# A change to a kernel

A Trainium2 kernel in raw Bass. Each change is traced through the code before it is run; then its result is given, and at the end why.

## The inputs

From the reference program:

~~~python
D_MODEL = 1024
BATCH = 1
SEQ = 512
DEPTH = 1
N_MEM = 256
CONV_CH = D_MODEL
CONV_WIDTH = 31
N_HEADS = 8
HEAD_DIM = D_MODEL // N_HEADS
ATTN_W = N_HEADS * HEAD_DIM
IDX_HEADS = 8
IDX_DIM = 64
TOPK_MAX = 256
Q_BLOCK = 128
X_HEADS = 4
X_HEAD_DIM = 128
X_W = X_HEADS * X_HEAD_DIM
D_FF = 4 * D_MODEL
EPS = 1e-6
IN_SIZES = (CONV_CH, CONV_CH, ATTN_W, ATTN_W, ATTN_W, IDX_HEADS * IDX_DIM, IDX_DIM, IDX_HEADS, D_MODEL, D_MODEL)
IN_WIDTH = sum(IN_SIZES)
ML_HEADS = 4
ML_QK = 64
ML_V = 128
ML_CONV = 4
ML_CHUNK = 64
MLA_HEADS = 8
MLA_NOPE = 64
MLA_ROPE = 32
MLA_V = 64
MLA_Q_RANK = 256
MLA_KV_RANK = 128
ROPE_THETA = 10000.0
D_FF_2 = 4 * D_MODEL
ML_WIDTH = ML_HEADS * ML_V
MLA_WIDTH = MLA_HEADS * MLA_V
MIX_WIDTH = ML_WIDTH + MLA_WIDTH
QK_COLS = 2 * ML_HEADS * ML_QK
GATE_COLS = 2 * ML_HEADS
IN_WIDTH_2 = QK_COLS + 2 * ML_WIDTH + GATE_COLS + MLA_Q_RANK + MLA_KV_RANK + MLA_ROPE
_drawn_inputs = setup_inputs
def setup_inputs(seed=0):
    out = dict(first_inputs(seed))
    for name, value in second_inputs(seed + 1).items():
        if name != "x":
            out[name + "_2"] = value
    return out
def setup_inputs(seed=0):
    import zlib
    import numpy as np
    out = dict(_drawn_inputs(seed))
    spreads = {}
    factors = {'norm_mix_g': 3.359,
     'b_gate': 8.0,
     'conv_ln_g': 5.128,
     'conv_ln_b': 5.342,
     'norm_x_g': 8.0,
     'norm_mem_g': 8.0,
     'conv_b_2': 15.195,
     'q_norm_2': 7.379,
     'kv_norm_2': 2.695,
     'norm_ffn_g': 4.187,
     'ml_head_norm_2': 7.511}
    for name, (base, spread) in spreads.items():
        noise = np.random.default_rng([zlib.crc32(name.encode()), seed]).standard_normal(out[name].shape)
        drawn = base * np.exp(spread * noise) if base else spread * noise
        out[name] = jnp.asarray(drawn.astype(out[name].dtype))
    for name, factor in factors.items():
        out[name] = (out[name] * factor).astype(out[name].dtype)
    return out
~~~

## The kernel

This version passes the check below. Parts that the changes do not touch are left out, as marked.

~~~python
from contextlib import ExitStack
import numpy as np
import concourse.bass as bass
from concourse import mybir
ALU = mybir.AluOpType
ACT = mybir.ActivationFunctionType
AX = mybir.AxisListType
F32 = mybir.dt.float32
F32R = mybir.dt.float32r
I32 = mybir.dt.int32
P = 128
D = 1024
KB = D // P
T = 512
# ... lines 15 to 22 left out
IDX_DIM = 64
# ... lines 24 to 44 left out
CH = {}
_n = 0
for _name, _count in STAGES:
    CH[_name] = _n
# ... lines 49 to 86 left out
gains_ready gate_step gated gates_done gates_late gates_turned gcols_done hg_hi hg_ready ki_split kr_moved
kv_keys_done kv_odd kv_values_done late_landed ln_added ln_hi ln_inv ln_root ln_scaled ln_silu ln_squared ln_sum
logits_ready mean2 mem_added mem_scaled mem_squared mix_added mix_hi mix_ready ml_conv ml_decay ml_den ml_diag
# ... lines 90 to 100 left out
BESIDE_DONE = {2: 0, 4: 1, 6: 2, 9: 3, 15: 4, 21: 5, 27: 6}
BESIDE_BANK = 7
CONV_AT = {0: 0, 5: 1}
SILU_AT = {4: (0, 2), 10: (1, 3)}
KEYS_AT = {0: (1,), 4: (2, 3), 8: (4, 5), 10: (6, 7)}
GATES_AT = 1
EARLY_GATES = 13
CONV_LATE = 2
CONV_EARLY = KB - CONV_LATE
TAPS_A_UNIT = 2
LN_ADD_AT = {4: 1, 8: 2, 12: 3, 16: 4, 20: 5, 24: 6, 31: 7}
LN_VAR_AFTER = 2
MEM_SCALE_AT = 26
def program(nc, stream, xT, memT, cols_in, consts_in, pos_in, out):
    with ExitStack() as ctx:
        def sem(name):
            return ctx.enter_context(nc.semaphore(name))
        def at(name, shape, offset, dt=F32):
            return nc.alloc_sbuf_tensor_at(name, shape, dt, offset=offset)
        W0, A0, B0, C0 = 2048, 34816, 67584, 101376
        G0, H0, QK0, BIAS0, KX0, TMP0, CON0 = 134144, 166912, 183296, 191488, 199680, 207872, 220160
        w_hi = at("w_hi", [P, RING, 1024], W0, F32R)
        w_raw = at("w_raw", [P, RING, 1024], W0 + 16384)
        w_lo = at("w_lo", [P, RING, 1024], W0 + 16384, F32R)
        a_hi = at("a_hi", [P, KB, T], A0, F32R)
        a_lo = at("a_lo", [P, KB, T], A0 + 16384, F32R)
        b_hi = at("b_hi", [P, KB, T], B0, F32R)
        b_lo = at("b_lo", [P, KB, T], B0 + 17408, F32R)
        c_hi = at("c_hi", [P, KB, T], C0, F32R)
        c_lo = at("c_lo", [P, KB, T], C0 + 16384, F32R)
        conv_in = at("conv_in", [P, KB, PAD + T], B0)
        conv_io = at("conv_io", [P, KB, T], B0 + 17408)
        gate_c = at("gate_c", [P, KB, T], G0)
        gate_a = at("gate_a", [P, KB, T], G0 + 16384)
        res = at("res", [P, KB, T], H0)
        values = at("values", [P, TB, D], H0)
        qT = at("qT", [P, 2, T], QK0)
        kT = at("kT", [P, 2, T], QK0 + 4096)
        rstd = at("rstd", [P, T], QK0)
        ssq = at("ssq", [P, T], QK0 + 2048)
        sq = at("sq", [P, 2, T], QK0 + 4096)
        bias = at("bias", [P, TB, T], BIAS0)
        kxT = at("kxT", [P, XH, M], KX0)
        vx = at("vx", [P, MB, XH * P], KX0 + 4096)
        probs = at("probs", [P, 2, T], TMP0 + 4096)
        probsT = at("probsT", [P, 2, T], TMP0 + 8192)
        cols = at("cols", [P, NCOLS], CON0)
        consts = at("consts", [P, NCONST], CON0 + 1792)
        small0 = CON0 + 1792 + NCONST * 4
        top8 = at("top8", [P, 3, 8], small0)
        wiT = at("wiT", [P, TB, IDX_HEADS], small0 + 96)
        rowmax = at("rowmax", [P, 2], small0 + 224)
        negmax = at("negmax", [P, 2], small0 + 256)
        rowsum = at("rowsum", [P, 2], small0 + 288)
        rowinv = at("rowinv", [P, 4], small0 + 320)
        g2g = at("g2g", [P, KB], small0 + 352)
        rtcol = at("rtcol", [P, TB], small0 + 448)
        gcols = at("gcols", [P, 2, TB, ML_HEADS], small0 + 2528)
        fcols = at("fcols", [P, TB, ML_HEADS], small0 + 2656)
        mcol = at("mcol", [P, 4, TB], small0 + 2720)
        ncol = at("ncol", [P, TB], small0 + 2784)
        spread = at("spread", [P, TB, P], TMP0 + 8192)
        x_raw = at("x_raw", [P, KB, T], G0)
        xu_hi = at("xu_hi", [P, KB, T], C0, F32R)
        xu_lo = at("xu_lo", [P, KB, T], C0 + 16384, F32R)
        mem_raw = at("mem_raw", [P, KB, M], G0 + 16384)
        mem_sq = at("mem_sq", [P, KB, M], G0 + 24576)
        mem_hi = at("mem_hi", [P, KB, M], B0 + 17408, F32R)
        mem_lo = at("mem_lo", [P, KB, M], B0 + 25600, F32R)
        mem_rstd = at("mem_rstd", [P, M + MB], TMP0)
# ... lines 171 to 177 stand in the diff
        ln_rstd = at("ln_rstd", [P, T], small0 + 480)
        ln_sq = at("ln_sq", [P, KB, T], B0)
        qxT = at("qxT", [P, XH, T], G0)
        xo_hi = at("xo_hi", [P, XH, T], C0, F32R)
        xo_lo = at("xo_lo", [P, XH, T], C0 + 16384, F32R)
        ff_t = at("ff_t", [P, 2, T], TMP0)
        ff_f = at("ff_f", [P, 2, T], TMP0 + 4096)
        ssq_g = at("ssq_g", [P, T], TMP0 + 8192)
        sq_g = at("sq_g", [P, T], TMP0 + 10240)
        cq_sq = at("cq_sq", [P, 3, T], TMP0)
        cq_rstd = at("cq_rstd", [P, 2, T], TMP0 + 6144)
        cq = at("cq", [P, 3, T], C0)
        cn_hi = at("cn_hi", [P, 3, T], TMP0, F32R)
        cn_lo = at("cn_lo", [P, 3, T], C0 + 24576, F32R)
        ogate = at("ogate", [P, ML_HEADS, T], C0 + 16384)
        qk_in = at("qk_in", [P, 4, ML_TAPS - 1 + T], G0)
        qk_ml = at("qk_ml", [P, 4, T], G0 + 8256)
        q_ml = [at(f"q_ml{h}", [P, T], o) for h, o in enumerate((G0, G0 + 4128, G0 + 2080, G0 + 6208))]
        v_ml = at("v_ml", [P, TB, ML_HEADS, ML_V + 1], G0 + 16448)
        v_mla = [at(f"v_mla{i}", [P, TB // 2, MLA_HEADS * MLA_V], o) for i, o in enumerate((B0 + 22528, G0 + 24704))]
        qh = at("qh", [P, MLA_HEADS, T], BIAS0)
        kh = at("kh", [P, MLA_HEADS, T], C0)
        gt = at("gt", [P, 6, T], B0)
        ropet = at("ropet", [P, 2, T], G0 + 24704)
        angle = at("angle", [P, 2, T], G0)
        rot = at("rot", [P, 2, T], B0 + 22528)
        krT = at("krT", [P, T], B0 + 26624)
        posi = at("posi", [P, T], G0 + 4096, I32)
        qrot = at("qrot", [P, 2, T], B0 + 28672)
        sT = at("sT", [P, 2, T], TMP0)
        decay = at("decay", [P, 2, T], B0 + 12288)
        negm_diag = at("negm_diag", [P, TB, P], B0 + 16384)
        mrow = at("mrow", [P, T], B0 + 18432)
        ml_square = at("ml_square", [P, T], B0 + 20480)
        ml_rows = at("ml_rows", [P, TB, P], C0 + 24576)
        hml = at("hml", [P, 2, T], QK0 + 4096)
        mix_hi = [a_hi[:, k, :] for k in range(KB)]
        mix_lo = [a_lo[:, k, :] for k in range(KB)]
        for k, hi, lo in ((4, B0 + 28672, B0 + 30720), (0, B0 + 2048, B0 + 4096), (5, C0 + 26624, C0 + 28672),
                          (6, C0 + 30720, B0 + 10240), (1, G0 + 28800, B0 + 26624)):
            mix_hi[k] = at(f"mix_hi{k}", [P, T], hi, F32R)[:, :]
            mix_lo[k] = at(f"mix_lo{k}", [P, T], lo, F32R)[:, :]
        o_rows = [at(f"o_rows{p}", [P, TB, P], o) for p, o in enumerate((C0 + 26624, C0, C0 + 4096, C0 + 8192))]
        mixed = at("mixed", [P, KB, T], C0)
        ffy = at("ffy", [P, KB, T], C0 + 16384)
        y_out = at("y_out", [P, KB, T], G0)
        m_rows = nc.dram_tensor("m_rows", [ML_HEADS, T], F32, kind="Internal").ap()
        def col(name, i=0, n=1, p0=0, p1=P):
            return cols[p0:p1, COL[name] + i:COL[name] + i + n]
        def con(name, n, i=0, p0=0, p1=P):
            return consts[p0:p1, CON[name] + i:CON[name] + i + n]
        ident = con("ident", P)
        ones = con("ones", P)
        eps = con("misc", 1, EPS_COL)
        ps = [ctx.enter_context(nc.psum_tensor(f"bank{i}", [P, 512], F32)) for i in range(8)]
        STAT = 4
        raw_landed = [sem(f"raw_landed{i}") for i in range(RING)]
        w_hi_done = sem("w_hi_done")
        w_lo_done = sem("w_lo_done")
        chunk_done = sem("chunk_done")
        evac_act = sem("evac_act")
        evac_dve = sem("evac_dve")
        cols_landed = sem("cols_landed")
        consts_landed = sem("consts_landed")
        mem_landed = sem("mem_landed")
        x_landed = [sem(f"x_landed{i}") for i in range(RING)]
        x_again = sem("x_landed_again")
        out_landed = sem("out_landed")
        sems = {n: sem(n) for n in SEMAPHORES.split()}
        block = ctx.enter_context(nc.Block())
# ... lines 248 to 276 left out
        def _(sp):
            for j, pieces in enumerate(((0, 1), (2,), (3,), ())):
# ... lines 279 to 283 left out
            with sp.Fori(1, CHUNKS // RING) as i:
                for j in range(RING):
                    sp.wait_ge(chunk_done, RING * i + j - (RING - 1))
# ... lines 287 to 297 left out
        def _(pool):
            nc.gpsimd.memset(conv_in[:, :, 0:PAD], 0.0).then_inc(sems["pad_zeroed"], 1)
            def remainder(c, j):
                pool.wait_ge(w_hi_done, c + 1)
                nc.gpsimd.tensor_tensor(w_lo[:, j, :], w_raw[:, j, :], w_hi[:, j, :].bitcast(F32),
                                        ALU.subtract).then_inc(w_lo_done, 1)
            last = CH["FF2"] // RING
            mix = CH["WO"] // RING
            spare = slice(NOPE + ROPE, P)
# ... lines 307 to 333 left out
            def ml_lo(h):
# ... lines 335 to 337 left out
                nc.gpsimd.tensor_tensor(mix_lo[h], hml[:, h % 2, :], mix_hi[h].bitcast(F32), ALU.subtract
# ... lines 339 to 371 left out
        def _(pe):
            def mm(o, l, r, start=True, stop=True):
                return nc.tensor.matmul(o, l, r, start=start, stop=stop)
            def three(o, wh, wl, xh, xl, start, stop):
                mm(o, wh, xh, start, False)
                mm(o, wh, xl, False, False)
                return mm(o, wl, xh, False, stop)
# ... lines 379 to 383 left out
            def chunk(c, slot, o, bank, hi, lo, width=T, ready=None, base=0, first=None, ks=range(KB)):
# ... lines 385 to 388 left out
                for k in ks:
                    if ready is not None:
                        pe.wait_ge(ready, base + k + 1)
                    m = three(ps[bank][:, 0:width], w_slot(w_hi, slot, k), w_slot(w_lo, slot, k),
                              hi[:, k, 0:width], lo[:, k, 0:width], k == 0, k == KB - 1)
                if ks[-1] == KB - 1:
                    m.then_inc(chunk_done, 1)
# ... lines 396 to 406 left out
            def token_major(c0, o0, blocks, hi, lo, ready=None, base=0, beside=None):
                for t in range(RING):
# ... lines 409 to 412 left out
                    for b in range(blocks):
                        if t == 0:
                            bank_free(o0 + b)
                        for kk in range(2):
# ... lines 417 to 422 left out
                            mm(o, xh, wh, k == 0, False)
                            mm(o, xh, wl, False, False)
                            m = mm(o, xl, wh, False, k == KB - 1)
                        if t == RING - 1 and b < blocks - 1:
                            m.then_inc(sems["rows_done"], 1)
                    m.then_inc(chunk_done, 1)
            def stat(n, bank, parts, width=T):
                for k, (s, v, part) in enumerate(parts):
                    if s is not None:
                        pe.wait_ge(s, v)
                    m = mm(ps[bank][:, 0:width], ones, part, k == 0, k == len(parts) - 1)
                m.then_inc(sems["stat_ready"], 1)
            def token_scales(squares, src, n, part=None, last=None):
                if part in (None, 0):
# ... lines 437 to 439 left out
                    for tb in range(TB):
                        b = slice(tb * P, (tb + 1) * P)
                        m = mm(ps[STAT][:, tb:tb + 1], src[:, b], ones[:, 0:1], True, last is None)
                        if last is not None:
                            m = mm(ps[STAT][:, tb:tb + 1], last[1][:, b], ones[:, 0:1], False, True)
                    m.then_inc(sems["stat_ready"], 1)
                if part in (None, 1):
                    pe.wait_ge(sems["spread_done"], n)
                    for tb in range(TB):
                        m = mm(ps[5][:, tb * P:(tb + 1) * P], ones, spread[:, tb, :])
                    m.then_inc(sems["scales_ready"], 1)
            def attend(G0, n_heads, score, value, hook=None):
# ... lines 452 to 457 left out
                def turn(n):
# ... lines 459 to 462 left out
                    for kb in range(keys_of(G, qb) // P):
                        r = slice(kb * P, (kb + 1) * P)
                        m = nc.tensor.transpose(turned_bank(U)[:, r], probs[:, U % 2, r], ident)
                    m.then_inc(sems["pT_ready"], 1)
                def values_out(n):
                    U, G, qb = 4 * G0 + n, G0 + n // 4, n % 4
                    pe.wait_ge(sems["pT_copied"], U + 1)
                    if qb == 0 and G > 0:
                        pe.wait_ge(sems["o_ready"], G)
                    nk = keys_of(G, qb) // P
                    for kb in range(nk):
                        m = mm(out_of(G)[0][:, qb * P:(qb + 1) * P], value(G, kb),
                               probsT[:, U % 2, kb * P:(kb + 1) * P], kb == 0, kb == nk - 1)
                    m.then_inc(sems["pv_done"], 1)
                scores(0)
                scores(1)
                for n in range(n_units):
                    if n + 2 < n_units:
                        scores(n + 2)
                    if hook is not None:
                        hook(n)
                    turn(n)
                    if n >= 1:
                        values_out(n - 1)
                values_out(n_units - 1)
            def x_scales(part, when):
                def beside(t):
                    if t == when:
                        if part == 0:
                            pe.wait_ge(consts_landed, 16)
                        token_scales((sems["squares_added"], KB - 1), x_sq[:, 0, :], 1, part)
                return beside
            token_major(CH["V"], O["V"], TB, xu_hi, xu_lo, sems["start_ready"], 0, x_scales(0, 3))
            token_major(CH["V"] + 4, O["V"] + 4, TB, xu_hi, xu_lo, beside=x_scales(1, 0))
            stage("QI", 4, a_hi, a_lo, T, sems["start_ready"], KB)
            pe.wait_ge(sems["qi_split"], 2)
            stage("KI", 1, a_hi, a_lo)
            pe.wait_ge(sems["mem_added"], 3)
            mm(ps[4][:, 0:M], ones, mem_sq[:, 0, :])
            for b in range(MB):
                m = mm(ps[4][:, M + b:M + b + 1], mem_sq[:, 0, b * P:(b + 1) * P], ones[:, 0:1])
            m.then_inc(sems["stat_ready"], 1)
            pe.wait_ge(evac_act, O["KI"] + 1)
            pe.wait_ge(sems["stat_root"], 1)
            for tb in range(TB):
                m = nc.tensor.transpose(ps[5][:, tb * IDX_HEADS:(tb + 1) * IDX_HEADS],
                                        wi_rows[0:IDX_HEADS, tb * P:(tb + 1) * P],
                                        ident[0:IDX_HEADS, 0:IDX_HEADS])
            m.then_inc(sems["wi_turned"], 1)
            def mem_keys(j, part):
                c, o = CH["MK"] + j, O["MK"] + j
                ks = (range(0, 3), range(3, 6), range(6, 8))[part]
                chunk(c, c % RING, o, o % RING, mem_hi, mem_lo, M, sems["start_ready"] if j == 0 else None, 2 * KB,
                      ks=ks)
            def mem_values(t, b):
                c, o = CH["MV"] + t, O["MV"] + b
                if b == 0:
                    pe.wait_ge(w_lo_done, c + 1)
                if t == 0:
                    bank_free(o)
                for kk in range(2):
                    k = 2 * t + kk
                    xh, xl = mem_hi[:, k, b * P:(b + 1) * P], mem_lo[:, k, b * P:(b + 1) * P]
                    wh, wl = w_slot(w_hi, c % RING, kk, T), w_slot(w_lo, c % RING, kk, T)
                    mm(ps[o % RING][:, :], xh, wh, k == 0, False)
                    mm(ps[o % RING][:, :], xh, wl, False, False)
                    m = mm(ps[o % RING][:, :], xl, wh, False, k == KB - 1)
                if t == RING - 1 and b < MB - 1:
                    m.then_inc(sems["rows_done"], 1)
                elif b == MB - 1:
# ... lines 533 to 547 stand in the diff
                    mem_values(n // 3 - 4, n % 3)
            stage("C", 16, a_hi, a_lo)
            stage("G", EARLY_GATES // RING * RING, a_hi, a_lo)
            for j in range(EARLY_GATES // RING * RING, EARLY_GATES):
                chunk(CH["G"] + j, (CH["G"] + j) % RING, O["G"] + j, (O["G"] + j) % RING, a_hi, a_lo)
            def qk_chunk(n, ks=range(KB)):
                c, o = CH["ATT"] + n, O["ATT"] + n
                if ks[0] == 0:
                    pe.wait_ge(evac_act, o - 1 if n >= 2 else O["ATT"])
                chunk(c, c % RING, None, n % 2, a_hi, a_lo, ks=ks)
            def dsa_score(G, qb, o):
                pe.wait_ge(evac_act, O["ATT"] + 2 * G + 2)
                return mm(o, qT[:, G % 2, qb * P:(qb + 1) * P], kT[:, G % 2, 0:(qb + 1) * P])
            def dsa_hook(n):
                filler, ks = (n - 2) // 2, range(4 * (n % 2), 4 * (n % 2) + 4)
                if filler >= 0:
                    qk_chunk(4 + filler, ks)
            for n in range(4):
                qk_chunk(n)
            pe.wait_ge(sems["conv_done"], CONV_EARLY)
            attend(DSA_G, HEADS, dsa_score,
                   lambda G, kb: values[:, kb, G * P:(G + 1) * P], dsa_hook)
            def ln_total(n):
                pe.wait_ge(sems["ln_added"], (KB - 1) * n)
                mm(ps[STAT][:, :], ones, ln_rstd[:, :]).then_inc(sems["ln_sum"], 1)
            pe.wait_ge(evac_act, DVE_FROM)
            ln_total(1)
            for j in range(KB):
                c, o = CH["AO"] + j, O["AO"] + j
                chunk(c, c % RING, o, o % RING, c_hi, c_lo, ready=sems["o_ready"] if j == 0 else None)
                if j == LN_VAR_AFTER:
                    ln_total(2)
            stage("CO", KB, b_hi, b_lo, ready=sems["convact_ready"])
            stage("MX", KB, a_hi, a_lo, ready=sems["mix_ready"])
            def xq_chunk(h, ks=range(KB)):
                if ks[0] == 0:
                    last = O["QX"] + (h - RING if h < XH - 1 else 0)
                    pe.wait_ge(evac_dve, last + 1 - DVE_FROM)
                chunk(CH["QX"] + h, (CH["QX"] + h) % RING, None, (3, 0, 1, 3)[h], b_hi, b_lo,
                      ready=sems["hg_ready"] if h == 0 else None, ks=ks)
            def x_hook(n):
                if n in X_FILLED:
                    quarter = 2 * 4 + X_FILLED.index(n)
                    xq_chunk(quarter // 4, range(2 * (quarter % 4), 2 * (quarter % 4) + 2))
            xq_chunk(0)
            stat(2, STAT, [(sems["ssq_added"], KB, ssq[:, :])])
            xq_chunk(1)
            def x_score(G, qb, o):
                h = G - X_G
                pe.wait_ge(evac_dve, O["QX"] + h + 1 - DVE_FROM)
                if h == 0 and qb < 2:
                    pe.wait_ge(sems["stat_root"], 3)
                return mm(o, qxT[:, h, qb * P:(qb + 1) * P], kxT[:, h, :])
            attend(X_G, XH, x_score, lambda G, kb: vx[:, kb, (G - X_G) * P:(G - X_G + 1) * P], x_hook)
            for j in range(XH):
                c = CH["OX"] + j
                pe.wait_ge(w_lo_done, c + 1)
                for r in range(2):
                    o = O["OX"] + 2 * j + r
                    bank_free(o)
                    for k in range(XH):
                        if j == 0 and r == 0:
                            pe.wait_ge(sems["o_ready"], X_G + k + 1)
                        m = three(ps[o % RING][:, :], w_slot(w_hi, c % RING, r * XH + k),
                                  w_slot(w_lo, c % RING, r * XH + k), xo_hi[:, k, :], xo_lo[:, k, :],
                                  k == 0, k == XH - 1)
                    if r == 0:
                        m.then_inc(sems["ox_first"], 1)
                m.then_inc(chunk_done, 1)
            def feed_forward(name, s, hset, norm):
# ... lines 618 to 649 left out
            for t in range(2):
# ... lines 651 to 663 left out
                m.then_inc(chunk_done, 1)
# ... lines 665 to 673 left out
            for j in range(TB):
# ... lines 675 to 679 left out
                m.then_inc(chunk_done if j == TB - 1 else sems["kv_values_done"], 1)
            chunk(CH["OA"], CH["OA"] % RING, O["OA"], O["OA"] % RING, a_hi, a_lo)
            def turn_gates():
                pe.wait_ge(evac_dve, O["VM"] - DVE_FROM)
                pe.wait_ge(sems["gates_done"], 1)
                for tb in range(TB):
                    for i, row in enumerate((0, 3)):
# ... lines 687 to 690 left out
            def values_step(tb, k):
# ... lines 692 to 696 left out
                bank = ps[BESIDE_BANK][:, :]
                xh, xl = a_hi[:, k, tb * P:(tb + 1) * P], a_lo[:, k, tb * P:(tb + 1) * P]
                wh, wl = w_slot(w_hi, c % RING, k % 2, T), w_slot(w_lo, c % RING, k % 2, T)
                mm(bank, xh, wh, k == 0, False)
                mm(bank, xh, wl, False, False)
                m = mm(bank, xl, wh, False, k == KB - 1)
                if tb == TB - 1 and k % 2 == 1:
                    m.then_inc(chunk_done, 1)
# ... lines 705 to 720 left out
            def ml_step(h, st):
                if 3 <= st < 3 + TB:
# ... lines 723 to 729 left out
                    mm(shared[:, 0:T - jb * P], qk_ml[:, 2 + h // 2, jb * P:(jb + 1) * P],
                       q_ml[h][:, jb * P:T]).then_inc(sems["ml_s"], 1)
                if 4 <= st < 4 + TB:
# ... lines 733 to 741 left out
                    for qb in range(jb, TB):
                        m = mm(ml_block(qb, ML_V + 1), part[:, (qb - jb) * P:(qb - jb + 1) * P], v_ml[:, jb, h, :],
# ... lines 744 to 756 left out
            def mla_score(G, qb, o):
# ... lines 758 to 761 left out
                return mm(o, qh[:, h, qb * P:(qb + 1) * P], kh[:, h, 0:(qb + 1) * P])
# ... lines 763 to 767 left out
            def latent_turn(n):
                pe.wait_ge(sems["p_ready"], U0 + n + 1)
                pe.wait_ge(sems["pT_copied"], U0 + n)
                for kb in range(n % 4 + 1):
                    r = slice(kb * P, (kb + 1) * P)
                    m = nc.tensor.transpose(ps[6][:, r], probs[:, n % 2, r], ident)
                m.then_inc(sems["pT_ready"], 1)
            def latent_values(n):
# ... lines 776 to 781 left out
                for kb in range(nk):
                    m = mm(ps[2][:, 0:MLA_V], probsT[:, n % 2, kb * P:(kb + 1) * P],
# ... lines 784 to 804 left out
            def wo_step(j, i):
# ... lines 806 to 820 left out
                if i == KB - 1:
                    m.then_inc(chunk_done, 1)
# ... lines 823 to 831 left out
            def norm_pre_mlp(k):
                pe.wait_ge(sems["res_sq"], 4 * KB + k + 1)
                mm(ps[STAT][:, :], ones, sq[:, k % 2, :], k == 0, k == KB - 1).then_inc(sems["post_summed"], 1)
# ... lines 835 to 838 left out
        def _(act):
            A = nc.scalar
            rounded = [0]
            def round_chunk(c, slot, turn):
                act.wait_ge(raw_landed[slot], 16 * turn)
                if not isinstance(c, int) or c >= RING:
                    act.wait_ge(chunk_done, c - (RING - 1))
# ... lines 846 to 851 left out
            def root(n, dst, bank, scale, width=T, sums=None):
# ... lines 853 to 856 left out
                A.activation(dst, ps[bank][:, 0:width], ACT.Sqrt, bias=eps, scale=scale).then_inc(sems["stat_root"], 1)
            def empty(c, o, dst, rows=slice(0, P), width=T, row_block=None):
                if row_block is None:
                    act.wait_ge(chunk_done, c + 1)
# ... lines 861 to 863 left out
            def attend(G0, n_heads, hook=None, after=None):
                n_units = 4 * n_heads
                def exps(n):
# ... lines 867 to 870 left out
                    r = slice(0, keys_of(G, qb))
                    A.activation(probs[:, U % 2, r], ps[4 + U % 2][:, r], ACT.Exp, bias=negmax[:, U % 2:U % 2 + 1],
                                 scale=-1.0, accum_out=rowsum[:, U % 2:U % 2 + 1]).then_inc(sems["p_ready"], 1)
                def turned(n):
# ... lines 875 to 878 left out
                    r = slice(0, keys_of(G, qb))
# ... lines 880 to 913 left out
            def values_out(half):
                for b in range(TB):
                    if b < TB - 1:
                        act.wait_ge(sems["rows_done"], half * (TB - 1) + b + 1)
                    else:
                        act.wait_ge(chunk_done, CH["V"] + 4 * half + 4)
# ... lines 920 to 938 left out
            low, high = slice(0, IDX_DIM), slice(IDX_DIM, 2 * IDX_DIM)
            for j in range(4):
                round_to(CH["QI"] + j)
                act.wait_ge(chunk_done, CH["QI"] + j + 1)
                bank = ps[(O["QI"] + j) % RING]
                A.copy(qi_parts[low, 2 * j, :], bank[low, :])
                A.copy(qi_parts[high, 2 * j + 1, :], bank[high, :]).then_inc(evac_act, 1)
            round_to(CH["KI"])
            act.wait_ge(chunk_done, CH["KI"] + 1)
            bank = ps[O["KI"] % RING]
            A.copy(ki_hi[low, :], bank[low, :])
            A.copy(ki_hi[high, :], bank[low, :])
            A.mul(wi_rows[0:IDX_HEADS, :], bank[IDX_DIM:IDX_DIM + IDX_HEADS, :],
                  float(IDX_HEADS) ** -0.5).then_inc(evac_act, 1)
            for n in range(3 * IDX_HEADS):
                qb = 1 + n // IDX_HEADS
                act.wait_ge(sems["logits_ready"], n + 1)
                if n >= 2:
                    act.wait_ge(sems["score_added"], n - 1)
                A.activation(relu[:, n % 2, 0:(qb + 1) * P], ps[6 + n % 2][:, 0:(qb + 1) * P], ACT.Relu,
                             scale=float(IDX_DIM) ** -0.5).then_inc(sems["relu_ready"], 1)
# ... lines 960 to 968 left out
            for j in range(16):
                c, o = CH["C"] + j, O["C"] + j
                round_to(c)
                act.wait_ge(chunk_done, c + 1)
# ... lines 973 to 976 left out
            for j in range(EARLY_GATES):
                c, o = CH["G"] + j, O["G"] + j
                round_to(c)
                act.wait_ge(chunk_done, c + 1)
                gate = (gate_c if j < KB else gate_a)[:, j % KB, :]
                A.activation(gate, ps[o % RING][:, :], ACT.Sigmoid, bias=col("b_gate", j)).then_inc(evac_act, 1)
            def empty_qk(n):
                c = CH["ATT"] + n
                round_to(c)
                act.wait_ge(chunk_done, c + 1)
# ... lines 987 to 1093 left out
            rr = slice(NOPE, NOPE + ROPE)
# ... lines 1095 to 1113 left out
            g4 = slice(0, ML_HEADS)
# ... lines 1115 to 1138 left out
            for t in range(2):
# ... lines 1140 to 1143 left out
                act.wait_ge(chunk_done, c + 1)
# ... lines 1145 to 1157 left out
            def ml_step(h, st):
# ... lines 1159 to 1186 left out
                if st == 11:
                    act.wait_ge(sems["ml_gated"], h + 1)
                    if h == 2:
                        act.wait_ge(chunk_done, CH["WO"])
                    A.copy(mix_hi[h], hml[:, h % 2, :]).then_inc(sems["ml_hi"], 1)
            cast_at = {9: CH["VM"] + 2, 10: CH["VM"] + 3, 11: CH["OM"], 16: CH["OM"] + 1, 22: CH["OM"] + 2, 28: CH["WO"]}
            def ml_hook(n):
# ... lines 1194 to 1203 left out
                for i, j in enumerate(SILU_AT.get(n, ())):
# ... lines 1205 to 1209 left out
                    for e in range(2):
                        r = slice(ML_QK * e, ML_QK * e + ML_QK)
# ... lines 1212 to 1215 left out
            def latent_exps(n):
# ... lines 1217 to 1219 left out
                r = slice(0, (n % 4 + 1) * P)
                A.activation(probs[:, n % 2, r], ps[4 + n % 2][:, r], ACT.Exp, bias=negmax[:, n % 2:n % 2 + 1],
                             scale=-1.0, accum_out=rowsum[:, n % 2:n % 2 + 1]).then_inc(sems["p_ready"], 1)
            def latent_turned(n):
                act.wait_ge(sems["pT_ready"], U0 + n + 1)
                act.wait_ge(sems["pv_done"], U0 + n - 1)
                r = slice(0, (n % 4 + 1) * P)
                A.copy(probsT[:, n % 2, r], ps[6][:, r]).then_inc(sems["pT_copied"], 1)
            def pair_hi(p):
                act.wait_ge(sems["o_turned"], p + 1)
                if p == MLA_HEADS // 2 - 1:
                    act.wait_ge(chunk_done, CH["WO"])
# ... lines 1232 to 1244 left out
            for j in range(KB):
# ... lines 1246 to 1248 left out
                else:
                    act.wait_ge(chunk_done, CH["WO"] + j + 1)
# ... lines 1251 to 1261 left out
        def _(dve):
# ... lines 1263 to 1277 left out
            def out_lo(G):
                o, hi, lo = out_of(G)
                dve.wait_ge(sems["o_hi"], G + 1)
                V.tensor_tensor(lo, o, hi.bitcast(F32), ALU.subtract).then_inc(sems["o_ready"], 1)
            def attend(G0, n_heads, hook=None):
                n_units = 4 * n_heads
                def mask(n):
                    U, G, qb = 4 * G0 + n, G0 + n // 4, n % 4
                    b = U % 2
                    dve.wait_ge(sems["s_ready"], U + 1)
                    if U >= 2:
                        dve.wait_ge(sems["p_ready"], U - 1)
                    r = slice(0, keys_of(G, qb))
                    o = ps[4 + b][:, r]
                    V.tensor_tensor_reduce(o, o, bias_of(G, qb), -scale_of(G), -TAKEN,
                                           ALU.add, ALU.min, negmax[:, b:b + 1]).then_inc(sems["s_masked"], 1)
                def normalise(n):
                    U, G, qb = 4 * G0 + n, G0 + n // 4, n % 4
                    b = U % 2
                    dve.wait_ge(sems["p_ready"], U + 1)
                    p = probs[:, b, 0:keys_of(G, qb)]
                    V.reciprocal(rowinv[:, b:b + 1], rowsum[:, b:b + 1]).then_inc(sems["p_inv"], 1)
                    dve.wait_ge(sems["p_inv"], U + 1)
                    V.tensor_scalar(p, p, rowinv[:, b:b + 1], None, ALU.mult).then_inc(sems["p_scaled"], 1)
                mask(0)
                mask(1)
                for n in range(n_units):
                    normalise(n)
                    if n + 2 < n_units:
                        mask(n + 2)
                    if hook is not None:
                        hook(n)
                    if n % 4 == 0 and n >= 4:
                        out_lo(G0 + n // 4 - 1)
                out_lo(G0 + n_heads - 1)
            def split_x(k):
                dve.wait_ge(sems["start_hi"], KB + k + 1)
                V.tensor_tensor(a_lo[:, k, :], x_raw[:, k, :], a_hi[:, k, :].bitcast(F32), ALU.subtract
                                ).then_inc(sems["start_ready"], 1)
            def add_start(k):
                dve.wait_ge(sems["squares"], k + 1)
                if k >= 2:
                    dve.wait_ge(sems["squares_added"], k - 1)
                V.tensor_tensor(x_sq[:, 0, :], x_sq[:, 0, :], x_sq[:, k, :], ALU.add).then_inc(sems["squares_added"], 1)
            dve.wait_ge(cols_landed, 16)
            V.tensor_tensor(g2g[:, :], col("norm_final_g", 0, KB), col("norm_pre_mix_2", 0, KB), ALU.mult
                            ).then_inc(sems["gains_ready"], 1)
            for k in range(KB):
                dve.wait_ge(sems["start_hi"], k + 1)
                V.scalar_tensor_tensor(out=xu_lo[:, k, :], in0=x_raw[:, k, :], scalar=col("norm_mix_g", k),
                                       in1=xu_hi[:, k, :].bitcast(F32), op0=ALU.mult, op1=ALU.subtract
                                       ).then_inc(sems["start_ready"], 1)
                if k >= 3 and k % 2 == 1:
                    for i in range(max(k - 3, 1), k - 1):
                        add_start(i)
            for i in range(KB - 2, KB):
                add_start(i)
            dve.wait_ge(consts_landed, 16)
            token_scales(0, 1)
            for k in range(KB):
                V.scalar_tensor_tensor(out=x_raw[:, k, :], in0=x_raw[:, k, :], scalar=col("norm_mix_g", k),
                                       in1=ps[5][:, :], op0=ALU.mult, op1=ALU.mult).then_inc(sems["start_scaled"], 1)
                if k >= 1:
                    split_x(k - 1)
            split_x(KB - 1)
            for k in range(KB):
                dve.wait_ge(sems["start_hi"], 2 * KB + k + 1)
                V.scalar_tensor_tensor(out=mem_lo[:, k, :], in0=mem_raw[:, k, :], scalar=col("norm_mem_g", k),
                                       in1=mem_hi[:, k, :].bitcast(F32), op0=ALU.mult, op1=ALU.subtract
                                       ).then_inc(sems["start_ready"], 1)
            low, high = slice(0, IDX_DIM), slice(IDX_DIM, 2 * IDX_DIM)
            def split_indexer(j):
                dve.wait_ge(evac_act, O["QI"] + j + 1)
                bank = ps_of(O["QI"] + j)
                for n, (own, other) in enumerate(((low, high), (high, low))):
                    if j < 4:
                        V.tensor_tensor(qi_parts[other, 2 * j + n, :], bank[own, :],
# ... lines 1355 to 1363 stand in the diff
                V.tensor_tensor(mem_sq[:, 0:half, :], mem_sq[:, 0:half, :], mem_sq[:, half:2 * half, :], ALU.add
                                ).then_inc(sems["mem_added"], 1)
                dve.wait_ge(sems["mem_added"], n + 1)
            for j in range(1, 5):
                split_indexer(j)
            dve.wait_ge(sems["wi_turned"], 1)
            V.tensor_copy(wiT[:, :, :], ps[5][:, 0:TB * IDX_HEADS].rearrange("p (t h) -> p t h", t=TB)
                          ).then_inc(sems["wi_copied"], 1)
            dve.wait_ge(sems["wi_copied"], 1)
            for n in range(3 * IDX_HEADS):
                qb, h = 1 + n // IDX_HEADS, n % IDX_HEADS
                s, r, w = score[:, qb, 0:(qb + 1) * P], relu[:, n % 2, 0:(qb + 1) * P], wiT[:, qb, h:h + 1]
                dve.wait_ge(sems["relu_ready"], n + 1)
                if h == 0:
                    V.tensor_scalar(s, r, w, None, ALU.mult).then_inc(sems["score_added"], 1)
                else:
                    dve.wait_ge(sems["score_added"], n)
                    V.scalar_tensor_tensor(out=s, in0=r, scalar=w, in1=s, op0=ALU.mult, op1=ALU.add
                                           ).then_inc(sems["score_added"], 1)
            for qb in range(1, TB):
                dve.wait_ge(sems["score_added"], 3 * IDX_HEADS)
                s = score[:, qb, qb * P:(qb + 1) * P]
                V.tensor_tensor(s, s, con("bias", P, T - P), ALU.add).then_inc(sems["score_masked"], 1)
            steps = 0
            dve.wait_ge(sems["score_masked"], TB - 1)
            for _ in range(TOPK // 8):
                for b in range(1, TB):
                    if steps >= 3:
                        dve.wait_ge(sems["topk_step"], steps - 2)
                    V.max(top8[:, b - 1, :], score[:, b, 0:(b + 1) * P]).then_inc(sems["topk_step"], 1)
                    steps += 1
                for b in range(1, TB):
                    dve.wait_ge(sems["topk_step"], steps - 2)
                    s = score[:, b, 0:(b + 1) * P]
                    V.match_replace(s, top8[:, b - 1, :], s, TAKEN).then_inc(sems["topk_step"], 1)
                    steps += 1
            dve.wait_ge(sems["topk_step"], steps)
            for b in range(1, TB):
                s = score[:, b, 0:(b + 1) * P]
                V.tensor_scalar(s, s, TAKEN_BELOW, MASKED, ALU.is_gt, ALU.mult).then_inc(sems["topk_done"], 1)
            dve.wait_ge(sems["pad_zeroed"], 1)
            dve.wait_ge(sems["stat_root"], 2)
            with dve.Fori(0, CONV_EARLY // 2) as r:
                def blk(t, e, a, b):
                    return t[:, bass.ds(2 * r + e, 1), a:b].rearrange("p o n -> p (o n)")
                for e in range(2):
                    dve.wait_ge(evac_act, 4 * r + (O["C"] + 2 * e + 2))
                    u = blk(conv_in, e, PAD, PAD + T)
                    V.tensor_tensor(u, u, blk(conv_io, e, 0, T), ALU.mult).then_inc(sems["gated"], 1)
                for k in range(TAPS):
                    for e in range(2):
                        acc = ps[4 + e][:, :]
                        u = blk(conv_in, e, k, k + T)
                        w = cols[:, bass.ds((2 * r + e) * TAPS + (COL["conv_w"] + k), 1)]
                        if k == 0:
                            dve.wait_ge(sems["gated"], 2 * r + (e + 1))
                            V.tensor_scalar(acc, u, w, cols[:, bass.ds(2 * r + (COL["conv_b"] + e), 1)],
                                            ALU.mult, ALU.add).then_inc(sems["tap_done"], 1)
                            continue
                        dve.wait_ge(sems["tap_done"], 2 * (TAPS - 1) * r + (2 * (k - 1) + e + 1))
                        last = k == TAPS - 1
                        V.scalar_tensor_tensor(out=blk(conv_io, e, 0, T) if last else acc, in0=u, scalar=w,
                                               in1=acc, op0=ALU.mult, op1=ALU.add
                                               ).then_inc(sems["conv_done"] if last else sems["tap_done"], 1)
            for j in range(CONV_EARLY, KB):
                dve.wait_ge(evac_act, O["C"] + 2 * j + 2)
                u = conv_in[:, j, PAD:]
                V.tensor_tensor(u, u, conv_io[:, j, :], ALU.mult).then_inc(sems["gated"], 1)
            def late_tap(i):
                j, k = CONV_EARLY + i // TAPS, i % TAPS
# ... lines 1434 to 1466 left out
            def gate_attn(j):
                dve.wait_ge(chunk_done, CH["AO"] + j + 1)
# ... lines 1469 to 1487 left out
            def split_conv(k):
                dve.wait_ge(sems["ln_hi"], k + 1)
                V.tensor_tensor(b_lo[:, k, :], conv_io[:, k, :], b_hi[:, k, :].bitcast(F32), ALU.subtract
# ... lines 1491 to 1501 left out
            for j in range(KB):
                dve.wait_ge(chunk_done, CH["CO"] + j + 1)
# ... lines 1504 to 1508 left out
                V.tensor_tensor(a_lo[:, j, :], gate_c[:, j, :], a_hi[:, j, :].bitcast(F32), ALU.subtract
# ... lines 1510 to 1520 left out
            def split_residual(hset, i, gain, hi, lo):
                dve.wait_ge(sems["hg_hi"], KB * (min(hset, 3)) + i + 1)
                V.scalar_tensor_tensor(out=lo[:, i, :], in0=res[:, i, :], scalar=gain,
                                       in1=hi[:, i, :].bitcast(F32), op0=ALU.mult, op1=ALU.subtract
                                       ).then_inc(sems["hg_ready"], 1)
            def accumulate(o, t, i, own=True):
                if own:
# ... lines 1528 to 1530 left out
            for j in range(KB):
                dve.wait_ge(chunk_done, CH["MX"] + j + 1)
# ... lines 1533 to 1536 left out
            def x_queries(h):
                dve.wait_ge(chunk_done, CH["QX"] + h + 1)
# ... lines 1539 to 1544 left out
            for j in range(KB):
                if j % 2 == 0:
                    dve.wait_ge(sems["ox_first"], j // 2 + 1)
                else:
                    dve.wait_ge(chunk_done, CH["OX"] + j // 2 + 1)
# ... lines 1550 to 1553 left out
            def ff_group(name, s, g, dst, last=None, beside=None):
                c0, o0 = CH[name], O[name]
                for j in range(2 * KB):
                    if beside is not None:
                        beside(j)
                    dve.wait_ge(chunk_done, g * 16 + (c0 + j + 1))
                    o = g * 16 + (o0 + j)
                    bank = ps[(o0 + j) % RING][:, :]
                    if j < KB:
# ... lines 1563 to 1566 left out
                        V.scalar_tensor_tensor(out=ff_t[:, j % 2, :], in0=bank, scalar=0.0, in1=rstd[:, :],
                                               op0=ALU.max, op1=ALU.mult).then_inc(evac_dve, 1)
                        dve.wait_ge(sems["f_hi"], f + 1)
                        V.tensor_tensor(b_lo[:, j, :], ff_f[:, j % 2, :], b_hi[:, j, :].bitcast(F32), ALU.subtract
                                        ).then_inc(sems["f_ready"], 1)
                    else:
                        i = j - KB
                        if s == 1 and isinstance(g, int) and g == 0:
                            V.tensor_copy(dst[:, i, :], bank).then_inc(evac_dve, 1)
                        else:
                            dve.wait_ge(evac_dve, g * 16 + (o0 + j - DVE_FROM))
                            V.tensor_tensor(dst[:, i, :], bank, dst[:, i, :], ALU.add).then_inc(evac_dve, 1)
# ... lines 1579 to 1594 left out
            rr = slice(NOPE, NOPE + ROPE)
# ... lines 1596 to 1600 left out
            def rotary(j):
# ... lines 1602 to 1605 left out
                if KB < j < KB + 3:
# ... lines 1607 to 1609 left out
                    stepwise(V.tensor_scalar(kq, kq, ROUND, ROUND, ALU.add, ALU.subtract), n + 2)
                    src = ang
                    for i, part in enumerate((PI_HI, PI_MID, PI_LO)):
# ... lines 1613 to 1633 left out
            for i in range(2):
                dve.wait_ge(chunk_done, CH["CQ"] + i + 1)
                V.tensor_tensor(cq[:, i, :], ps_of(O["CQ"] + i), rt[:, :], ALU.mult).then_inc(evac_dve, 1)
            dve.wait_ge(chunk_done, CH["CKV"] + 1)
            V.tensor_tensor(cq[:, 2, :], ps_of(O["CKV"]), rt[:, :], ALU.mult).then_inc(evac_dve, 1)
            dve.wait_ge(chunk_done, CH["KR"] + 1)
# ... lines 1640 to 1644 left out
            def qk_out(j):
                dve.wait_ge(chunk_done, CH["QK"] + j + 1)
                V.tensor_tensor(qk_in[:, j, ML_TAPS - 1:], ps_of(O["QK"] + j), rt[:, :], ALU.mult
                                ).then_inc(evac_dve, 1)
            def qk_tap(pair, k):
                for e, j in enumerate((pair, pair + 2)):
# ... lines 1651 to 1669 left out
            g4 = slice(0, ML_HEADS)
# ... lines 1671 to 1677 left out
            for i in range(3):
                dve.wait_ge(sems["cn_hi_done"], i + 1)
                V.tensor_tensor(cn_lo[:, i, :], cq[:, i, :], cn_hi[:, i, :].bitcast(F32), ALU.subtract
# ... lines 1681 to 1690 left out
            chained(V.tensor_tensor(gt[g4, 1, :], gt[g4, 1, :], gt[g4, 2, :], ALU.subtract))
            chained(V.tensor_tensor_scan(gt[g4, 3, :], gt[g4, 1, :], gt[g4, 5, :], 0.0, ALU.add, ALU.add))
            for t in range(2):
                o = O["UQ"] + 4 * t
                for i, table in enumerate((cosT, sinT)):
# ... lines 1696 to 1708 left out
            for j in range(TB):
                if j < TB - 1:
                    dve.wait_ge(sems["kv_values_done"], j + 1)
                else:
                    dve.wait_ge(chunk_done, CH["UKV"] + 1)
                V.tensor_copy(v_mla[j // 2][:, j % 2, :], ps_of(O["UKV"] + 4 + j)).then_inc(evac_dve, 1)
            chained(V.tensor_tensor(gt[g4, 0, :], gt[g4, 0, :], gt[g4, 3, :], ALU.subtract))
            chained(V.tensor_tensor_scan(gt[g4, 4, :], gt[g4, 5, :], gt[g4, 0, :], 0.0, ALU.add, ALU.max))
            V.tensor_tensor(gt[g4, 3, :], gt[g4, 3, :], gt[g4, 4, :], ALU.add).then_inc(sems["gates_done"], 1)
            def gate_out(j, bank):
                V.tensor_tensor(ogate[:, j, :], bank, rt[:, :], ALU.mult).then_inc(evac_dve, 1)
            dve.wait_ge(chunk_done, CH["OA"] + 1)
            gate_out(0, ps_of(O["OA"]))
            V.memset(v_ml[:, :, :, ML_V:ML_V + 1], 1.0).then_inc(sems["ml_ones"], 1)
            def beside_out(i):
                bank = ps[BESIDE_BANK][:, :]
                if i < TB:
                    if i < TB - 1:
                        dve.wait_ge(sems["vm_rows"], i + 1)
                    else:
                        dve.wait_ge(chunk_done, CH["VM"] + TB)
                    dve.wait_ge(sems["rt_cols"], 1)
                    V.tensor_scalar(v_ml[:, i, :, 0:ML_V], bank.rearrange("p (h v) -> p h v", h=ML_HEADS),
                                    rtcol[:, i:i + 1], None, ALU.mult).then_inc(evac_dve, 1)
                else:
                    dve.wait_ge(chunk_done, CH["OM"] + i - TB + 1)
                    gate_out(i - TB + 1, bank)
            def ml_step(h, st):
# ... lines 1737 to 1745 left out
                if 3 <= st < 3 + TB:
# ... lines 1747 to 1752 left out
                    w = slice(0, T - jb * P)
# ... lines 1754 to 1756 left out
                if st == 8:
                    dve.wait_ge(sems["ml_sq"], h + 1)
                    dve.wait_ge(sems["floors_done"], 1)
                    for i, sign in enumerate((-1.0, 1.0)):
                        for b in range(2):
                            c = slice(2 * b, 2 * b + 2)
# ... lines 1763 to 1812 left out
            def latent_inverse(n):
                dve.wait_ge(sems["p_ready"], U0 + n + 1)
                b = slice(n % 4, n % 4 + 1)
# ... lines 1816 to 1822 left out
            def pair_lo(p):
                dve.wait_ge(sems["o_hi"], MLA_G + p + 1)
                V.tensor_tensor(mix_lo[ML_HEADS + p], ps[2][:, :], mix_hi[ML_HEADS + p].bitcast(F32), ALU.subtract
# ... lines 1826 to 1841 left out
            for j in range(KB):
                dve.wait_ge(chunk_done, CH["WO"] + j + 1)
# ... lines 1844 to 1877 left out
def _stream(i):
    w1, w2 = i["w_in"][0], i["w_in_2"][0]
    kv, chunks = i["wx_kv"][0], []
    def blocks(w, n, c0=0):
        chunks.extend(_block(w, slice(c0 + P * j, c0 + P * (j + 1))) for j in range(n))
    def rows(w, c0):
        chunks.extend(_block(w[2 * P * t:2 * P * (t + 1)], slice(c0, c0 + T)) for t in range(4))
    ca, cg, q0, k0, v0 = 0, D, 2 * D, 3 * D, 4 * D
    qi0 = 5 * D
    ki0 = qi0 + IDX_HEADS * IDX_DIM
    wi0 = ki0 + IDX_DIM
# ... lines 1889 to 1893 left out
    ki[:, 0:IDX_DIM + IDX_HEADS] = w1[:, ki0:g0]
# ... lines 1895 to 1910 left out
    for j in range(XH):
        chunks.append(np.concatenate([_block(wo, slice(P * (2 * j + r), P * (2 * j + r + 1))) for r in range(2)], 1))
# ... lines 1913 to 1936 left out
    for h in range(0, MLA_HEADS, 4):
# ... lines 1938 to 1941 left out
        chunks.append(np.concatenate([_block(w, slice(0, P)) for w in parts], 1))
# ... lines 1943 to 2000 left out
~~~

## The check

Each version is built for the chip and then run in the instruction-level simulator with its race detector on. The run must end, and the outputs must be finite and agree with the reference within bounds. A version can fail by a data race, a semaphore race, a deadlock, NaN or inf, wrong values, a read of memory that it has not written, or a refusal by the build. The simulator fills memory that was never written with NaN and refuses most reads of bytes that still belong to an earlier tile.

## Change 1, to the kernel above

~~~diff
--- before.py
+++ after.py
@@ -171,7 +171,8 @@
         x_sq = at("x_sq", [P, KB, T], B0 + 17408)
         qi_parts = at("qi_parts", [P, IDX_HEADS, T], C0, F32R)
         ki_hi = at("ki_hi", [P, T], C0 + 16384, F32R)
-        ki_lo = at("ki_lo", [P, T], C0 + 18432, F32R)
+        ki_lo = at("ki_lo", [P, 2, T], C0 + 18432, F32R)
+        ki_pad = at("ki_pad", [P, 2, T], C0 + 18432)
         wi_rows = at("wi_rows", [P, T], C0 + 26624)
         relu = at("relu", [P, 2, T], TMP0)
         score = bias
@@ -533,15 +534,14 @@
                     m.then_inc(chunk_done, 1)
             for n in range(3 * IDX_HEADS):
                 qb, h = 1 + n // IDX_HEADS, n % IDX_HEADS
-                r = slice(IDX_DIM * (h % 2), IDX_DIM * (h % 2) + IDX_DIM)
                 if n >= 2:
                     pe.wait_ge(sems["relu_ready"], n - 1)
                 o, keys, b = ps[6 + n % 2][:, 0:(qb + 1) * P], slice(0, (qb + 1) * P), slice(qb * P, (qb + 1) * P)
                 if n == 0:
                     pe.wait_ge(sems["qi_split"], IDX_HEADS)
-                    pe.wait_ge(sems["ki_split"], 2)
+                    pe.wait_ge(sems["ki_split"], 4)
                 mm(o, qi_parts[:, h, b], ki_hi[:, keys], True, False)
-                mm(o, qi_parts[r, h, b], ki_lo[r, keys], False, True).then_inc(sems["logits_ready"], 1)
+                mm(o, qi_parts[:, h, b], ki_lo[:, h % 2, keys], False, True).then_inc(sems["logits_ready"], 1)
                 if n < 12:
                     mem_keys(n // 3, n % 3)
                 elif n % 3 < MB:
@@ -1355,9 +1355,12 @@
                                         qi_parts[own, 2 * j + n, :].bitcast(F32), ALU.subtract
                                         ).then_inc(sems["qi_split"], 1)
                     else:
-                        V.tensor_tensor(ki_lo[own, :], bank[low, :], ki_hi[low, :].bitcast(F32), ALU.subtract
+                        V.tensor_tensor(ki_lo[own, n, :], bank[low, :], ki_hi[low, :].bitcast(F32), ALU.subtract
                                         ).then_inc(sems["ki_split"], 1)
             split_indexer(0)
+            dve.wait_ge(chunk_done, CH["V"] + 8)
+            for n, other in enumerate((high, low)):
+                V.memset(ki_pad[other, n, :], 0.0).then_inc(sems["ki_split"], 1)
             V.tensor_tensor(mem_sq[:, :, :], mem_raw[:, :, :], mem_raw[:, :, :], ALU.mult).then_inc(sems["mem_squared"], 1)
             dve.wait_ge(sems["mem_squared"], 1)
             for n, half in enumerate((4, 2, 1)):
~~~

### Trace

**Step 1. The diff, hunk by hunk.**
- Hunk 1: `ki_lo` grows from `[P, T]` to `[P, 2, T]` at C0+18432, F32R. A new F32 name `ki_pad` covers the same bytes.
- Hunk 2: the PE indexer loop drops `r`, waits for `ki_split` 4 instead of 2, and its second matmul takes all 128 partitions with `ki_lo[:, h % 2, keys]`. Banks 6 and 7 and `logits_ready` are as before.
- Hunk 3: DVE writes `ki_lo[own, n, :]`. After `split_indexer(0)` it waits for `chunk_done` at CH["V"]+8 and issues two memsets on `ki_pad`, each with one `ki_split` increment.

**Step 2. Where do the new bytes lie?** A row of T fp32 is 2048 bytes, so `ki_lo` now covers C0+18432 to C0+22528. Its neighbours are `qi_parts`, C0 to C0+16384 (8 x 2048), `ki_hi`, C0+16384 to C0+18432, and `wi_rows`, from C0+26624. None overlaps. `relu` is at TMP0, `mem_hi` and `mem_lo` run from B0+17408 to B0+33792, which equals C0 (67584+33792 = 101376), and `x_raw` is at G0. The added 2048 bytes sit inside the area already used by `xu_lo`, so SBUF use does not grow. The printed names over these bytes that matter at this time are `xu_lo` k=1 (C0+18432) and k=2 (C0+20480); `c_lo` comes later.

**Step 3. Can a memset overwrite `xu_lo` while PE still reads it?** The readers are the two `token_major` calls over V, chunks CH["V"] to CH["V"]+7. The last chunk of the second call ends with `m.then_inc(chunk_done, 1)`, which takes the count to CH["V"]+8. The Trainium skill's TensorE page says that matmuls start and complete in program order, so that increment covers every earlier V read. DVE executes `dve.wait_ge(chunk_done, CH["V"] + 8)` before the first memset. Moreover, `split_indexer(0)` has already waited for `evac_act` O["QI"]+1, which ACT gives after `chunk_done` CH["QI"]+1, and PE runs QI after V. The overwrite is ordered twice over. DVE's own earlier `xu_lo` writes are ordered through `start_ready`, on which PE waited, followed by this chain.

**Step 4. Does the added wait or its place close a cycle?** DVE needs only V complete there. PE's V work needs `start_ready` and the token scales' `spread_done`; all the DVE work behind these stands earlier, in the split loops and `token_scales(0, 1)`. PE's next dependence on DVE is `pe.wait_ge(sems["qi_split"], 2)`, given by `split_indexer(0)` before the new wait. Then comes `mem_added` 3, produced after the memsets, which wait for nothing further. No cycle forms.

**Step 5. Are both halves of both slots written?** For j=4, n=0 gives own=low: `ki_lo[0:64, 0]` gets bank[low] minus `ki_hi[low]`. n=1 gives own=high: `ki_lo[64:128, 1]` gets the same difference. The memset loop is `for n, other in enumerate((high, low))`: n=0 clears `[64:128, 0]`, n=1 clears `[0:64, 1]`. The four rectangles partition the `[128, 2, T]` tile and are disjoint, so the memsets and the differences need no order among themselves. The bytes read under `ki_lo` but written under `ki_pad` are at the same address, with the same shape and four-byte elements. No byte is left at the old `xu_lo` value.

**Step 6. `ki_split` by hand.** The memsets raise it by 1 each, giving 2; `split_indexer(4)` raises it by 2 more, giving 4. All printed increments are on DVE, the total is 4, and PE waits for 4, so all of them are needed and no other set of increments meets the wait. Had the wait stayed at 2, the memsets alone would have met it; the diff moved it. The printed code has no other wait on this name. Whether a left-out line waits on it cannot be seen.

**Step 7. Is the arithmetic the same?** ACT copies bank[low] to `qi_parts[low, 2j]` and bank[high] to `qi_parts[high, 2j+1]`. DVE's split writes the remainder to the other half.
- h=0: low holds the high part of q, high holds its remainder. The first matmul against `ki_hi` (k in both halves) gives q_hi k_hi + q_lo k_hi. The second takes slot 0: q_hi k_lo + q_lo times 0.
- h=1: high holds the high part, low the remainder. Slot 1 has data in high and zero in low, so the second gives 0 + q_hi k_lo.
- n=11 (qb=2, h=3) reads keys 0:384 of slot 1, and n=23 (qb=3, h=7) reads keys 0:512 of slot 1. Both lie inside T.

The old matmul contracted only the h % 2 half, which is the q_hi half, so the sums match. The multiplied remainders are finite and `qi_split` 8 is awaited, so zero times NaN does not occur.

**Step 8. Are the operands legal?** The new matmul has lhsT [128, 128] and rhs [128, up to 512], both starting at partition 0, in one bank. Its output has 128 partitions as before, and the start and stop flags are unchanged: `True, False` then `False, True` in one bank. The memsets start at partitions 64 and 0, in SBUF, with F32 output. The changed `tensor_tensor` has one PSUM input and one SBUF input, so the rule on SBUF inputs in different quadrants does not apply. `ki_lo[own, n, :]` is a unit-step row at an element-aligned address.

One question stays: PE reads as F32R bytes that an F32 memset wrote. Zero has no low bits, so its value needs no rounding. Could the build object to a matmul operand not produced in F32R? The `ki_lo` name itself has an F32R producer, and the zeros go through a separate allocation. The Trainium skill does not say what a builder checks here, so some doubt remains.

**Step 9. Neighbours on DVE.** The first memset follows writes of `qi_parts[other, 0..1]` in C0 to C0+4096, disjoint bytes. The square after it reads `mem_raw` and writes `mem_sq`, also disjoint, and keeps its own `mem_squared` wait.

**Step 10. Later reuse of C0+20480 to C0+22528.** `c_lo[:, 2, :]` is written by `out_lo(2)` on DVE. Before that DVE has waited for `relu_ready` up to 24, each of which follows a `logits_ready` increment attached to the second matmul. The reads of `ki_lo` are therefore complete. Banks 6 and 7 keep the `relu_ready` n-1 guard, so the wider contraction opens no new bank overlap.

**Step 11. Weighing.** No fault follows from the printed lines. The riskiest new access is the memset of `ki_pad` over `xu_lo` bytes, closed by `dve.wait_ge(chunk_done, CH["V"] + 8)`; its handover to PE is closed by `pe.wait_ge(sems["ki_split"], 4)`. What remains is a builder objection to F32-written zeros read as F32R, or an unseen wait. The forecast is a pass.

Verdict before the run: it passes the check (chance of passing: 88 in 100).

### Result

The version read memory that it had not written, or went out of bounds.

~~~text
RuntimeError: Attempt to read data for sbuf tensor ki_lo_100 (id: 57) accessed memory that's potentially conflicting with
  - ki_pad_101 (line 119, 
~~~

## Trying a fix

The message refuses a read through `ki_lo`, listed as `ki_lo_100`, because its bytes conflict with `ki_pad_101`; the rest, after "line 119,", is cut. `V.memset(ki_pad[other, n, :], 0.0)` writes partitions 64 to 127 of slot 0 and 0 to 63 of slot 1 under `ki_pad`. Only the opposite halves are then written under `ki_lo`. The new second matmul reads `ki_lo[:, h % 2, keys]` over all 128 partitions, so at h=0 its upper half still belongs to the other name. Step 5 took equal addresses as enough. The zeros must be written under `ki_lo`. A subtraction of `ki_hi` from itself in `split_indexer(4)` does so with the same F32R-producing instruction as the remainder.

~~~diff
--- before.py
+++ after.py
@@ -173,5 +173,4 @@
         ki_hi = at("ki_hi", [P, T], C0 + 16384, F32R)
         ki_lo = at("ki_lo", [P, 2, T], C0 + 18432, F32R)
-        ki_pad = at("ki_pad", [P, 2, T], C0 + 18432)
         wi_rows = at("wi_rows", [P, T], C0 + 26624)
         relu = at("relu", [P, 2, T], TMP0)
@@ -1358,8 +1357,8 @@
                         V.tensor_tensor(ki_lo[own, n, :], bank[low, :], ki_hi[low, :].bitcast(F32), ALU.subtract
                                         ).then_inc(sems["ki_split"], 1)
+                        V.tensor_tensor(ki_lo[other, n, :], ki_hi[low, :].bitcast(F32),
+                                        ki_hi[low, :].bitcast(F32), ALU.subtract
+                                        ).then_inc(sems["ki_split"], 1)
             split_indexer(0)
-            dve.wait_ge(chunk_done, CH["V"] + 8)
-            for n, other in enumerate((high, low)):
-                V.memset(ki_pad[other, n, :], 0.0).then_inc(sems["ki_split"], 1)
             V.tensor_tensor(mem_sq[:, :, :], mem_raw[:, :, :], mem_raw[:, :, :], ALU.mult).then_inc(sems["mem_squared"], 1)
             dve.wait_ge(sems["mem_squared"], 1)
~~~

All four half-rows are now written under `ki_lo`, and finite `ki_hi` minus itself is zero. Four increments of `ki_split` still meet the wait for 4. The `evac_act` wait in `split_indexer(4)` follows KI, hence every V read of `xu_lo`, so the dropped wait is not needed. Both SBUF inputs start at partition 0. No space is added. The remaining risk is a second fault hidden behind the refused read. Chance of passing: 90 in 100.

The patched version passed the check.

The run confirms that zeros written as `ki_lo` satisfy the check, with four increments and without the `chunk_done` wait; the patched version was not run on a chip. The bytes were zeros before too, so only the check is quieted. Given up is zeroing before the KI result: the zeros now wait for it.

## Why change 1 failed

The rule comes from the check's text: the simulator "refuses most reads of bytes that still belong to an earlier tile". Before the change both halves of `ki_lo` were written by `split_indexer(4)` under the one name that PE read. On a chip the bytes would be zeros in both the failing and the patched version, with the order held by semaphore waits; only the checker objects.

The trace in hindsight. Step 5 went wrong: "The bytes read under `ki_lo` but written under `ki_pad` are at the same address, with the same shape and four-byte elements." It never asked which tensor owned the bytes at the read. The check's own sentence on bytes of an earlier tile, set beside the two `at(...)` lines and the `ki_pad` memset, showed the refusal before the run. Step 8 came back to the "separate allocation" but treated it only as a question of F32R at build time, and step 11 carried that doubt forward. Step 11's "No fault follows from the printed lines" is therefore false. Step 4 also erred, without effect on the result: after V, PE's next dependence on DVE is not `qi_split` 2, because `stage("QI", 4, a_hi, a_lo, T, sems["start_ready"], KB)` stands before that wait. `split_x` gives those counts before the new wait, so there is still no cycle. The kernel's own habit was a clue: it crosses dtypes by `.bitcast(F32)` on the same tensor, as in `ki_hi[low, :].bitcast(F32)`. Steps 6 and 7 hold: the patched version keeps the total of 4 and the same zero halves. It drops the wait that step 3 cites first and rests on that step's second order, through `evac_act`.

To carry over. When a change adds a second SBUF name over the same bytes, check for each read that every byte it covers, in each partition, was last written through the tensor being read; for most reads an equal address and a correct semaphore do not satisfy this simulator, while a write through the tensor that is read does.
